# A change to a kernel

A Trainium2 kernel in Tile. Each change is traced through the code before it is run; then its result is given, and at the end why.

## The inputs

From the reference program:

~~~python
D_MODEL = 1024
BATCH = 1
SEQ = 512
DEPTH = 2
MIX_WIDTH = D_MODEL // 2
N_BRANCH = 3
A_HEAD_DIM = 64
A_HEADS = MIX_WIDTH // A_HEAD_DIM
A_WIDTH = A_HEADS * A_HEAD_DIM
A_RANK_W = 64
A_RANK_A = 64
A_RANK_G = 128
A_GN_EPS = 64e-5
B_KEY_DIM = 128
B_VAL_DIM = 128
B_HEADS = MIX_WIDTH // B_VAL_DIM
B_WIDTH = B_HEADS * B_VAL_DIM
B_CHUNK = 64
C_HEAD_DIM = 64
C_HEADS = MIX_WIDTH // C_HEAD_DIM
C_KV_HEADS = 2
C_WIDTH = C_HEADS * C_HEAD_DIM
IDX_HEADS = 4
IDX_DIM = C_HEAD_DIM
TOPK_MAX = 256
Q_BLOCK = 128
ROPE_THETA = 10000.0
D_FF = 2816
CONV_WIDTH = 3
NORM_EPS = 1e-6
A_COLS = 3 * A_WIDTH + A_RANK_W + A_RANK_A + A_RANK_G
B_COLS = 4 * B_WIDTH
C_COLS = C_WIDTH + 2 * C_KV_HEADS * C_HEAD_DIM + IDX_HEADS * IDX_DIM + IDX_DIM + IDX_HEADS
GATE_COLS = N_BRANCH * D_MODEL
IN_COLS = A_COLS + B_COLS + C_COLS + GATE_COLS
kernel_name = 'hybrid_rwkv7_hgrn2_dsa_block'
F32 = jnp.float32
_drawn_inputs = setup_inputs
def setup_inputs(seed: int = 0) -> dict:
    key = jax.random.key(seed)
    ks = iter(jax.random.split(key, 32))
    def nrm(shape, scale):
        return jax.random.normal(next(ks), shape, F32) * scale
    def uni(shape, lo, hi):
        return jax.random.uniform(next(ks), shape, F32, lo, hi)
    f2 = 2 * D_FF
    return {
        'x': nrm((BATCH, SEQ, D_MODEL), 1.0),
        'norm_mix_g': 1.0 + nrm((DEPTH, D_MODEL), 0.02),
        'w_in': nrm((DEPTH, D_MODEL, IN_COLS), D_MODEL ** -0.5),
        'a_mu': uni((DEPTH, A_COLS), 0.0, 1.0),
        'a_w0': uni((DEPTH, A_WIDTH), -5.0, 0.0),
        'a_w_up': nrm((DEPTH, A_RANK_W, A_WIDTH), 0.5 * A_RANK_W ** -0.5),
        'a_a0': nrm((DEPTH, A_WIDTH), 0.5),
        'a_a_up': nrm((DEPTH, A_RANK_A, A_WIDTH), 0.5 * A_RANK_A ** -0.5),
        'a_g_up': nrm((DEPTH, A_RANK_G, A_WIDTH), A_RANK_G ** -0.5),
        'a_k_k': 0.85 + nrm((DEPTH, A_WIDTH), 0.05),
        'a_k_a': 1.0 + nrm((DEPTH, A_WIDTH), 0.05),
        'a_r_k': nrm((DEPTH, A_HEADS, A_HEAD_DIM), 0.1),
        'a_gn_g': 1.0 + nrm((DEPTH, A_WIDTH), 0.02),
        'a_gn_b': nrm((DEPTH, A_WIDTH), 0.02),
        'b_lb_logits': nrm((DEPTH, B_HEADS * B_KEY_DIM), 1.0),
        'b_gn_g': 1.0 + nrm((DEPTH, B_WIDTH), 0.02),
        'w_branch': nrm((DEPTH, N_BRANCH, MIX_WIDTH, D_MODEL), MIX_WIDTH ** -0.5),
        'w_o': nrm((DEPTH, D_MODEL, D_MODEL), D_MODEL ** -0.5),
        'norm_ffn_g': 1.0 + nrm((DEPTH, D_MODEL), 0.02),
        'w_up': nrm((DEPTH, D_MODEL, f2), D_MODEL ** -0.5),
        'conv_w': nrm((DEPTH, CONV_WIDTH, f2), CONV_WIDTH ** -0.5),
        'conv_b': nrm((DEPTH, f2), 0.02),
        'w_down': nrm((DEPTH, D_FF, D_MODEL), D_FF ** -0.5),
        'norm_final_g': 1.0 + nrm((D_MODEL,), 0.02),
    }
def setup_inputs(seed=0):
    import zlib
    import numpy as np
    out = dict(_drawn_inputs(seed))
    spreads = {}
    factors = {'a_w_up': 3.794,
     'a_k_k': 3.387,
     'a_gn_g': 5.715,
     'a_gn_b': 5.148,
     'b_gn_g': 5.258,
     'norm_final_g': 8.461,
     'norm_ffn_g': 5.02,
     'conv_b': 4.824}
    for name, (base, spread) in spreads.items():
        noise = np.random.default_rng([zlib.crc32(name.encode()), seed]).standard_normal(out[name].shape)
        drawn = base * np.exp(spread * noise) if base else spread * noise
        out[name] = __import__('jax').numpy.asarray(drawn.astype(out[name].dtype))
    for name, factor in factors.items():
        out[name] = (out[name] * factor).astype(out[name].dtype)
    return out
~~~

## The kernel

This version passes the check below. Parts that the changes do not touch are left out, as marked.

~~~python
import math
from contextlib import ExitStack, contextmanager
import numpy as np
import concourse.bass as bass
import concourse.tile as tile
from concourse import mybir
from concourse._compat import with_exitstack
F32 = mybir.dt.float32
F32R = mybir.dt.float32r
I32 = mybir.dt.int32
AF = mybir.ActivationFunctionType
ALU = mybir.AluOpType
PSUM = bass.MemoryType.PSUM
P = 128
D = 1024
T = 512
KT = D // P
DEPTH = 2
MW = 512
D_FF = 2816
NF = D_FF // P
A0, B0, C0, G0 = 0, 1792, 3840, 4932
NORM_EPS = 1e-6
A_GN_EPS = 64e-5
CH = 64
NCH = T // CH
NEG = -1e30
FILL = -3e38
SENT = -3.3e38
TOPK = 128
NT, NRAW, NHL, NRT = 48, 3, 2, 3
def schedule(f):
    pt = 5.12
    out = [(0, 10.3, 2 * pt, f["common"]), (10.3, 26, 3 * pt, f["pa"][0])]
    a = 26.0
    for i in range(4):
        out.append((a + 120 * i, a + 120 * (i + 1), PAIR, f["a"][i]))
    c0, c1 = 95.0, 235.0
    out.append((c0, c1, CMIX, f["c"]))
    for i, (b0, b1) in enumerate(((c1, 300), (300, 370), (370, 450), (450, 510))):
        out.append((b0, b1, HEAD, f["b"][i]))
    def fill(t0, t1, *tasks):
        rate = (t1 - t0) / sum(c for c, _ in tasks)
        for c, m in tasks:
            out.append((t0, t0 + c * rate, c, m))
            t0 += c * rate
    pa, pb = [(3 * pt, m) for m in f["pa"]], [(4 * pt, m) for m in f["pb"]]
    fill(a, c0 - 1, (9 * pt, f["pc"]))
    fill(c0, c1 - 1, pa[1], (8 * pt, f["gb"]), pb[0], pa[2])
    fill(c1 + 1, 509, pb[1], pa[3], pb[2], (12 * pt, f["mc"]), pb[3], (8 * pt, f["ga"]))
    fill(511, 560, (4 * pt, f["mb"]), (4 * pt, f["ma"]))
    return out
PAIR, CMIX, HEAD = 64.0, 91.0, 32.0
def shape_constants():
    p = np.arange(P)
    cols, parts = {}, []
    def add(name, a):
        a = np.ascontiguousarray(a, np.float32).reshape(P, -1)
        cols[name] = (sum(x.shape[1] for x in parts), a.shape[1])
        parts.append(a)
    eye = np.eye(P)
    head = (p[:, None] // 64 == p[None, :] // 64).astype(np.float64)
    swap = (p[:, None] == (p[None, :] ^ 32)).astype(np.float64)
    add("ident", eye)
    add("ones", np.ones((P, P)))
# ... lines 66 to 68 left out
    add("center", eye - head / 64)
    s, t = p[:, None] % 64, p[None, :] % 64
    add("gmask", np.where(p[None, :] < 64, s < t, s <= t))
    add("causal_fill", np.where(p[None, :] <= p[:, None], 0.0, FILL))
    add("causal_neg", np.where(p[None, :] <= p[:, None], 0.0, NEG))
    r, c = p[:, None] % 32, np.arange(32)[None, :]
    add("eye32", r == c)
    for m in (1, 2, 4, 8, 16):
        low = (r // (2 * m) == c // (2 * m)) & (r // m % 2 == 1) & (c // m % 2 == 0)
        up = (r // (2 * m) == c // (2 * m)) & (r // m % 2 == 0) & (c // m % 2 == 1)
        add(f"low{m}", low)
        add(f"up{m}", up)
    half = 32
    inv = np.float32(10000.0) ** (-np.arange(half, dtype=np.float32) * np.float32(2.0 / 64))
    ang = np.arange(T, dtype=np.float32)[:, None] * inv[None, :].astype(np.float32)
    cos, sin = np.cos(ang).astype(np.float32).T, np.sin(ang).astype(np.float32).T
    rope = np.stack([cos[p % 32], np.where(p[:, None] % 64 < 32, -1.0, 1.0) * sin[p % 32]])
    return np.concatenate(parts, 1), cols, np.ascontiguousarray(rope, np.float32)
CONST, CCOL, ROPE = shape_constants()
CHEAD = CCOL["swap"][0]
VEC, CONV = {}, 4 * 2 * NF
def _vec_cols():
    at = 0
    for name, n in (("norm_mix_g", 8), ("a_mu", 14), ("a_w0", 4), ("a_a0", 4), ("a_k_k", 4), ("a_k_a", 4),
                    ("a_r_k", 4), ("a_gn_g", 4), ("a_gn_b", 4), ("lb0", 4), ("lb1", 4), ("b_gn_g", 4),
                    ("norm_ffn_g", 8), ("norm_final_g", 8)):
        VEC[name] = (at, n)
        at += n
    return at
NVEC = _vec_cols()
def lay_vectors(g):
    cols = []
    for lay in range(DEPTH):
        rows = {"lb0": g["b_lb_logits"][0], "lb1": g["b_lb_logits"][lay], "norm_final_g": g["norm_final_g"]}
        for name in VEC:
            v = rows[name] if name in rows else g[name][lay]
            cols.append(v.reshape(-1, P).T)
        for j in range(3):
            cols.append(g["conv_w"][lay, j].reshape(-1, P).T)
        cols.append(g["conv_b"][lay].reshape(-1, P).T)
    return np.ascontiguousarray(np.concatenate(cols, 1))
@with_exitstack
def tile_hybrid_trunk(ctx: ExitStack, tc: tile.TileContext, x, vectors, w_in, a_w_up, a_a_up, a_g_up, w_branch, w_o,
                      w_up, w_down, consts, rope_cs, out, taps=None, depth=DEPTH, verbose=False):
    nc = tc.nc
    pe, dve, act, pool = nc.tensor, nc.vector, nc.scalar, nc.gpsimd
    cp = ctx.enter_context(tc.tile_pool(name="cp", bufs=1))
    hp = ctx.enter_context(tc.tile_pool(name="hp", bufs=1))
    wp = ctx.enter_context(tc.tile_pool(name="wp", bufs=2))
    mm = ctx.enter_context(tc.tile_pool(name="mm", bufs=2, space=PSUM))
    lx = [ctx.enter_context(tc.tile_pool(name=f"lx{i}", bufs=3, space=PSUM)) for i in range(2)]
    at = {"main": 0, "feed": -4000000}
    now = ["main"]
    @contextmanager
    def prio(kind):
        at[now[-1]] = tc.cur_priority
        now.append(kind)
        tc.cur_priority = at[kind]
        try:
            yield
        finally:
            at[now.pop()] = tc.cur_priority
            tc.cur_priority = at[now[-1]]
    def bank():
        return mm.tile([P, T], F32, name="acc")
    def lane_bank(i):
        return lambda: lx[i].tile([P, T], F32, name=f"lane{i}")
    mbank = lane_bank(0)
    headsel = None
    def tap(name, ap, lo=None):
        if taps and name in taps:
            nc.sync.dma_start(taps[name], ap)
    cst = cp.tile([P, CONST.shape[1]], F32, name="cst")
    vct = cp.tile([P, vectors.shape[1]], F32, name="vct")
    act.dma_start(cst[:, :CHEAD], consts[:, :CHEAD])
    act.dma_start(vct, vectors)
    act.dma_start(cst[:, CHEAD:], consts[:, CHEAD:])
    def cc(name):
        o, n = CCOL[name]
        return cst[:, o:o + n]
    ident, ones = cc("ident"), cc("ones")
    eps_n, eps_a, one_c = (cc("eps")[:, i:i + 1] for i in range(3))
    upmask = {}
    mk = cp.tile([P, 5, 32], I32, name="upmask")
    for i, m in enumerate((1, 2, 4, 8, 16)):
        dve.tensor_copy(mk[:, i], cc(f"up{m}"))
        upmask[m] = mk[:, i]
    def row_tiles(tag, dt=F32):
        return [hp.tile([P, T], dt, name=f"{tag}{k}") for k in range(KT)]
    h = row_tiles("h")
    for k in range(KT):
        nc.sync.dma_start(h[k], x[k])
    gate_out = [[tc.dram_tile([P, T], F32, name=f"gate{n}_{k}") for k in range(KT)] for n in range(2)]
    hold = [tc.dram_tile([P, T], F32, name=f"hold{k}") for k in range(KT)]
    pbd = [cp.tile([P, 4, P], F32, name=f"pbd{i}") for i in range(2)]
    for t_ in pbd:
        pool.memset(t_, 0.0)
    def rsqrt(y, t, x):
        dve.tensor_scalar(y.bitcast(I32), x.bitcast(I32), 1, None, op0=ALU.logical_shift_right)
        dve.tensor_scalar(y.bitcast(I32), y.bitcast(I32), -1, 0x5f3759df, op0=ALU.mult, op1=ALU.add)
        for _ in range(3):
            dve.tensor_mul(t, y, y)
            dve.scalar_tensor_tensor(t, t, -0.5, x, op0=ALU.mult, op1=ALU.mult)
            dve.scalar_tensor_tensor(y, t, 1.5, y, op0=ALU.add, op1=ALU.mult)
    def group_sums(ps, sq, sel, n):
        for w in range(4):
            pe.matmul(ps[:, n * w:n * w + n], sq[:, w * P:(w + 1) * P], sel, start=True, stop=True)
    def spread(ps, y, n):
        m = P // n
        for w in range(4):
            for i in range(n):
                pe.matmul(ps[m * i:m * i + m, w * P:(w + 1) * P], y[:, n * w + i:n * w + i + 1].to_broadcast([P, m]),
                          ident, start=True, stop=True)
    def split(hi, lo, src, eng=None):
        act.copy(hi, src)
        (eng or pool).tensor_sub(lo, src, hi.bitcast(F32))
    def wload(src):
        kk, n = src.shape[0] // P, src.shape[1]
        with prio("feed"):
            raw = wp.tile([P, 1024], F32, name="wraw", bufs=NRAW)
            vr = views(raw, kk, n)
            nc.sync.dma_start(vr, src.rearrange("(k p) n -> p k n", p=P))
            hi = wp.tile([P, 1024], F32R, name="whi", bufs=NHL)
            lo = wp.tile([P, 1024], F32R, name="wlo", bufs=NHL)
            vh, vl = views(hi, kk, n), views(lo, kk, n)
            split(vh, vl, vr)
        return vh, vl
    def views(t_, kk, n):
        return t_[:, :kk * n].rearrange("p (k n) -> p k n", n=n)
    def big(ps, src, xh, xl, k0=0, first=True, last=True, c0=0, w=None):
        wh, wl = w or wload(src)
        n, kk = ps.shape[0], wh.shape[1]
        for k in range(kk):
            pe.matmul(ps, wh[:, k, c0:c0 + n], xh[k0 + k], start=first and k == 0, stop=False)
            pe.matmul(ps, wh[:, k, c0:c0 + n], xl[k0 + k], start=False, stop=False)
            pe.matmul(ps, wl[:, k, c0:c0 + n], xh[k0 + k], start=False, stop=last and k == kk - 1)
            yield 0.64
    vecs = []
    for lay in range(depth):
        o = lay * (NVEC + CONV)
        vecs.append((vct[:, o:o + NVEC], vct[:, o + NVEC:o + NVEC + CONV].rearrange("p (a b) -> p a b", a=4),
                     cp.tile([P, 64], F32, name=f"vex{lay}")))
    def col(lay, name, i=0):
        o, _ = VEC[name]
        return vecs[lay][0][:, o + i:o + i + 1]
    EX = {}
# ... lines 215 to 217 left out
    def ex(lay, name, i=0):
        o, _ = EX[name]
        return vecs[lay][2][:, o + i:o + i + 1]
    def derive(lay):
        v, _, e = vecs[lay]
        def vv(name):
            o, n = VEC[name]
            return v[:, o:o + n]
        def ee(name):
            o, n = EX[name]
            return e[:, o:o + n]
# ... lines 229 to 234 left out
        if lay > 0:
            d = cp.tile([P, 12], F32, name=f"lbt{lay}")
# ... lines 237 to 246 left out
    class Norm:
        def __init__(self, pool_, lay, name, hh=None, hl=None):
            self.pool, self.lay, self.name, self.hh, self.hl = pool_, lay, name, hh, hl
            self.acc = pool_.tile([P, T], F32, name="nacc", bufs=1)
        def take(self, k):
            g = col(self.lay, self.name, k)
            act.activation(self.hh[k], h[k], AF.Copy, scale=g)
            dve.scalar_tensor_tensor(self.hl[k], h[k], g, self.hh[k].bitcast(F32), op0=ALU.mult, op1=ALU.subtract)
            self.square(k)
        def square(self, k):
            if k == 0:
                act.activation(self.acc, h[k], AF.Square)
            else:
                sq = self.pool.tile([P, T], F32, name="nsq", bufs=2)
                act.activation(sq, h[k], AF.Square)
                dve.tensor_add(self.acc, self.acc, sq)
        def rows(self):
            rb = cp.tile([P, T], F32, name="nrb")
            ss = mbank()
            group_sums(ss, self.acc, ones[:, 0:1], 1)
            st = self.pool.tile([P, 12], F32, name="nst", bufs=1)
            ms, tt, y1 = (st[:, 4 * i:4 * i + 4] for i in range(3))
            dve.tensor_scalar(ms, ss[:, 0:4], 1.0 / D, NORM_EPS, op0=ALU.mult, op1=ALU.add)
            rsqrt(y1, tt, ms)
            ps = mbank()
            spread(ps, y1, 1)
            act.copy(rb, ps)
            self.rb = rb
        def scaled(self, k, u):
            dve.scalar_tensor_tensor(u, h[k], col(self.lay, self.name, k), self.rb, op0=ALU.mult, op1=ALU.mult)
    feed = dict(left=0, src=None, rb=None, tmp=None, then=None)
    def gates(lay, n, dst):
        g0 = G0 + n * D
        for d in range(KT):
            ps = bank()
            yield from big(ps, w_in[lay, :, g0 + d * P:g0 + d * P + P], uh, ul)
            t_ = rp.tile([P, T], F32, name="rt", bufs=NRT)
            with prio("feed"):
                act.activation(t_, ps, AF.Tanh, scale=0.5)
            act.dma_start(dst[d], t_)
    def merge(lay, n, ys, th, mg, done=None):
        g0 = G0 + n * D
        yh, yl = ys()
        if not mg:
            mg.extend(row_tiles("h"))
        for half in range(4):
            w = wload(w_branch[lay, n, :, half * 256:(half + 1) * 256])
            for j in range(2):
                d = half * 2 + j
                t_ = mg[d] if n == 2 else rp.tile([P, T], F32, name="rt", bufs=NRT)
                if th is None:
                    ps = bank()
                    yield from big(ps, w_in[lay, :, g0 + d * P:g0 + d * P + P], uh, ul)
                    with prio("feed"):
                        act.activation(t_, ps, AF.Tanh, scale=0.5)
                else:
                    with prio("feed"):
                        nc.sync.dma_start(t_, th[d])
                ps = bank()
                yield from big(ps, None, yh, yl, c0=j * P, w=w)
                with prio("feed"):
                    dve.scalar_tensor_tensor(t_, t_, 1.0, ps, op0=ALU.add, op1=ALU.mult)
                    if n != 2:
                        dve.tensor_add(mg[d], mg[d], t_)
                    if done:
                        done(d)
    def project(src, use):
        nonlocal uh, ul
        ps = bank()
        n = src.shape[1]
        ps = ps if n == P else ps[:n]
        late = feed["left"] > 0
        if late:
            yield from big(ps, src, *feed["src"])
            feed["left"] -= 1
        else:
            yield from big(ps, src, uh, ul)
        with prio("feed"):
            if late:
                t_ = feed["tmp"]()
                dve.tensor_mul(t_, ps, feed["rb"])
                ps = t_
            r = use(ps)
        if late and feed["left"] == 0:
            uh, ul = feed["then"]()
        return r
    def project_c(lay, st):
        hs = row_tiles("h")
        st.update(q=hs[0:4], kd=[t2(f"ck{i}") for i in range(2)], qi=hs[4:6], kid=hs[6], vn=hs[7],
                  win=mp.tile([P, 4, 4], F32, name="win"))
        cos, sin, swap = t2("cos"), t2("sin"), cc("swap")
        act.dma_start(cos, rope_cs[0])
        act.dma_start(sin, rope_cs[1])
        kid, kd, win = st["kid"], st["kd"], st["win"]
        every, lo_, hi_ = slice(0, P), slice(0, 64), slice(64, P)
        c0 = C0
        def rope(ps, n, outs):
            ts = rp.tile([P, T], F32, name="rt", bufs=NRT)
            act.copy(ts[:n], ps[:n])
            p2_ = bank()
            pe.matmul(p2_[:n], swap[:n, :n], ts[:n], start=True, stop=True)
            a = rp.tile([P, T], F32, name="ra")
            pool.tensor_mul(a[:n], ts[:n], cos[:n])
            dve.tensor_mul(ts[:n], p2_[:n], sin[:n])
            for dst, r in outs:
                dve.tensor_add(dst, a[r], ts[r])
        def index_keys(ps):
            wis = rp.tile([P, T], F32, name="ra")
            act.activation(wis[64:68], ps[64:68], AF.Copy, scale=0.0625)
            pw = bank()
            for tb in range(4):
                pe.transpose(pw[:, 4 * tb:4 * tb + 4], wis[64:68, tb * P:(tb + 1) * P], ident[64:68, 64:68])
            dve.tensor_copy(win, pw[:, 0:16].rearrange("p (b c) -> p b c", b=4))
            rope(ps, 64, [(kid[0:64], lo_), (kid[64:P], lo_)])
        def natural(dst):
            def use(ps):
                vt = rp.tile([P, T], F32, name="rt", bufs=NRT)
                act.copy(vt, ps)
                pv = bank()
                for tb in range(4):
                    pe.transpose(pv[:, tb * P:(tb + 1) * P], vt[:, tb * P:(tb + 1) * P], ident)
                dve.tensor_copy(dst, pv)
            return use
        def cols(o, n=P):
            return w_in[lay, :, c0 + o:c0 + o + n]
        for j in range(2):
            yield from project(cols(768 + P * j), lambda ps: rope(ps, P, [(st["qi"][j], every)]))
        yield from project(cols(1024, 68), index_keys)
        yield from project(cols(512), lambda ps: rope(ps, P, [(kd[0][0:64], lo_), (kd[0][64:P], lo_),
                                                              (kd[1][0:64], hi_), (kd[1][64:P], hi_)]))
        yield from project(cols(640), natural(st["vn"]))
        for j in range(4):
            yield from project(cols(P * j), lambda ps: rope(ps, P, [(st["q"][j], every)]))
    def branch_c(st, mbank, cbank, y):
        s2 = t2
        yh, yl = y
        q, kd, qi, kid, win = st["q"], st["kd"], st["qi"], st["kid"], st["win"]
        vn = st["vn"].rearrange("p (b c) -> p b c", b=4)
        def select(tb):
            S = P * (tb + 1)
            sc = s2("sc")
            for ih in range(4):
# ... lines 389 to 395 left out
                if ih == 0:
                    dve.tensor_scalar_mul(sc[:, :S], rl[:, :S], wc)
                else:
                    dve.scalar_tensor_tensor(sc[:, :S], rl[:, :S], wc, sc[:, :S], op0=ALU.mult, op1=ALU.add)
                yield S * 1.3e-3
            dve.tensor_add(sc[:, S - P:S], sc[:, S - P:S], cc("causal_fill"))
            m8 = mp.tile([P, 8], F32, name="m8")
            for _ in range(TOPK // 8):
# ... lines 404 to 408 left out
        def attend(tb, bias):
            S = P * (tb + 1)
            for kv in range(2):
                pr = [s2("pr") for g in range(4)]
                for g in range(4):
# ... lines 414 to 418 left out
                    st_ = mp.tile([P, 4], F32, name="cst", bufs=4)
# ... lines 420 to 428 left out
                for sb in range(tb + 1):
# ... lines 430 to 433 left out
                    pts = s2("pts")
                    act.copy(pts, pt)
                    for par in range(2):
                        pe.matmul(yp[64 * par:64 * par + 64, :256], vn[:, sb, kv * 64:kv * 64 + 64],
                                  pts[:, par * 256:par * 256 + 256], start=(sb == 0), stop=(sb == tb))
                    yield 0.9
                for i in range(2):
                    split(yh[2 * kv + i][:, tb * P:(tb + 1) * P], yl[2 * kv + i][:, tb * P:(tb + 1) * P],
                          yp[:, i * P:(i + 1) * P], dve)
        bias = cc("causal_neg")
        for tb in range(4):
            nxt = None
            if tb < 3:
                nxt = yield from select(tb + 1)
            yield from attend(tb, bias)
            bias = nxt
    DC = -math.exp(-0.5)
    def shift_mix(lay, mt, dst):
        def use(ps):
            act.activation(dst, ps, AF.Copy, scale=ex(lay, "omu", mt))
            dve.scalar_tensor_tensor(dst[:, 1:], ps[:, :T - 1], col(lay, "a_mu", mt), dst[:, 1:], op0=ALU.mult,
                                     op1=ALU.add)
        return use
    def common_a(lay, st):
        wa, gd = t2("wa"), t2("gd")
        for j, dst in enumerate((wa, gd)):
            yield from project(w_in[lay, :, A0 + 1536 + P * j:A0 + 1664 + P * j], shift_mix(lay, 12 + j, dst))
        act.activation(wa[0:64], wa[0:64], AF.Tanh)
        act.activation(gd, gd, AF.Tanh, scale=0.5)
        dve.tensor_scalar(gd, gd, 0.5, 0.5, op0=ALU.mult, op1=ALU.add)
        st["com"] = (wa, gd)
    def project_a(lay, pr, st):
        ts = []
        for i, nm in enumerate("rkv"):
            c0 = A0 + 512 * i + P * pr
            ts.append(t2(f"a{nm}"))
            yield from project(w_in[lay, :, c0:c0 + P], shift_mix(lay, 4 * i + pr, ts[-1]))
        st["rkv", pr] = ts
    def pair_a(lay, pr, st, lane, mbank, y):
        s2 = t2
        cbank = mbank
        r, k, v = st["rkv", pr]
        wa, gd = st["com"]
        c_ = slice(pr * P, (pr + 1) * P)
        wup = mp.tile([P, 2, P], F32, name="wug", bufs=2)
        with prio("feed"):
            act.dma_start(wup[0:64, 0], a_w_up[lay, :, c_])
            act.dma_start(wup[64:P, 0], a_a_up[lay, :, c_])
            act.dma_start(wup[:, 1], a_g_up[lay, :, c_])
        def ch(t):
            return t.rearrange("p (c t) -> p c t", t=CH)
# ... lines 485 to 498 left out
        gam = mp.tile([P, NCH, CH + 1], F32, name=f"gam{lane}")
# ... lines 500 to 508 left out
        rs = mp.tile([P, 24], F32, name=f"ars{lane}")
# ... lines 510 to 520 left out
        AR = [s2("AR").rearrange("p (c a t) -> p c a t", a=2, t=CH) for _ in range(2)]
        BK = [s2("BK").rearrange("p (c a t) -> p c a t", a=2, t=CH) for _ in range(2)]
# ... lines 523 to 533 left out
        def AR_(rows, c):
            return AR[c // 4][rows, c % 4]
        def BK_(rows, c):
            return BK[c // 4][rows, c % 4]
        def pack(name, n):
            p_ = s2(name).rearrange("p (n c t) -> p n c t", n=2, t=32)
            return [p_[:, i] for i in range(n)]
        (N, U), (Tt, X) = pack("NU", 2), pack("TX", 2)
        L21 = mp.tile([P, NCH, 32], F32, name=f"L21{lane}")
        def half_bank():
            return mbank()[:, :P].rearrange("p (c t) -> p c t", t=32)
        def bc(name):
            return cc(name).unsqueeze(1).to_broadcast([P, 4, 32])
        def quad(fn, n):
            for c in range(4):
                for q in range(4):
                    fn(c, q, slice(32 * q, 32 * q + 32))
                if c % 2:
                    yield n
        def sub(q):
            return slice(64 * (q // 2), 64 * (q // 2) + 64), slice(32 * (q % 2), 32 * (q % 2) + 32)
        for g in range(2):
            cg = slice(4 * g, 4 * g + 4)
            pn = half_bank()
            def f(c, q, o):
                rows, sb = sub(q)
                pe.matmul(pn[o, c], BK[g][rows, c, 0, sb], AR[g][rows, c, 0, sb], start=True, stop=True,
                          tile_position=(rows.start, o.start))
            yield from quad(f, 0.4)
            act.copy(N[:, cg], pn)
            dve.transpose(Tt[:, cg], N[:, cg])
            dve.tensor_mul(Tt[:, cg], Tt[:, cg], bc("low1"))
# ... lines 566 to 574 left out
        for hd in range(2):
            o = slice(64 * hd + 32, 64 * hd + 64)
            act.copy(L21[o], p21[o])
        yield 0.8
        VV = [s2("VV").rearrange("p (c d) -> p c d", c=4) for _ in range(2)]
        BKn = [s2("BKn").rearrange("p (c d) -> p c d", c=4) for _ in range(2)]
        for g in range(2):
            pv = cbank()
            for c in range(4):
                pe.matmul(pv[64:P, c * P:(c + 1) * P], v[:, (4 * g + c) * CH:(4 * g + c + 1) * CH], cc("center"),
                          start=True, stop=True)
            act.copy(VV[g][64:P], pv[64:P].rearrange("p (c d) -> p c d", c=4))
            pb = cbank()
            for c in range(4):
                pe.transpose(pb[:, c * P:(c + 1) * P], BK[g][:, c].rearrange("p a t -> p (a t)"), ident)
            act.copy(BKn[g], pb.rearrange("p (c d) -> p c d", c=4))
            yield 1.5
        Gs = [[s2("Gs").rearrange("p (c d) -> p c d", c=4) for _ in range(2)] for _ in range(2)]
        gmask = cc("gmask").unsqueeze(1).to_broadcast([P, 4, P])
        for hd in range(2):
            rows = slice(64 * hd, 64 * hd + 64)
# ... lines 596 to 608 left out
        LV = s2("LV").rearrange("p (c t) -> p c t", t=CH)
# ... lines 610 to 617 left out
        for m in (2, 4, 8, 16):
# ... lines 619 to 624 left out
            for g in range(2):
                cg = slice(4 * g, 4 * g + 4)
                pt = half_bank()
                yield from quad(lambda c, q, o: pe.matmul(pt[o, c], U[o, 4 * g + c], X[o, 4 * g + c], start=True,
                                                          stop=True, tile_position=(o.start, o.start)), 0.4)
                dve.tensor_add(Tt[:, cg], Tt[:, cg], pt)
# ... lines 631 to 637 left out
        for hd in range(2):
            o = slice(64 * hd, 64 * hd + 32)
            act.copy(X[o], p1[o])
        p2_ = mbank()[:, :256].rearrange("p (c t) -> p c t", t=32)
        for c in range(NCH):
# ... lines 643 to 647 left out
        for hd in range(2):
            lo_, hi_ = slice(64 * hd, 64 * hd + 32), slice(64 * hd + 32, 64 * hd + 64)
            dve.tensor_copy(Uf[lo_, :, 0:32], U[lo_])
            act.copy(Uf[lo_, :, 32:64], p2_[lo_])
            pool.memset(Uf[hi_, :, 0:32], 0.0)
            dve.tensor_copy(Uf[hi_, :, 32:64], U[hi_])
        SS = s2("SS").rearrange("p (c t) -> p c t", t=CH)
        for c in range(NCH):
# ... lines 656 to 659 left out
            else:
# ... lines 661 to 664 left out
                p1s = mp.tile([P, CH], F32, name=f"p1s{lane}")
                dve.tensor_add(p1s, p1[:, :64], LV[:, c])
            for hd in range(2):
# ... lines 668 to 670 left out
                if hd == 0:
                    act.copy(vv[0:64, cc_, rows], sa[0:64, :64])
                else:
                    dve.tensor_copy(vv[0:64, cc_, rows], sa[0:64, :64])
            if c < NCH - 1:
# ... lines 676 to 682 left out
                else:
                    Sg = mp.tile([P, CH], F32, name=f"Sg{lane}")
# ... lines 685 to 687 left out
        Y = mbank()
# ... lines 689 to 702 left out
        rs = mp.tile([P, 24], F32, name=f"ars{lane}")
# ... lines 704 to 707 left out
        yt = s2("yt")
        act.copy(yt, Y)
        dve.tensor_mul(yt, yt, yb)
        dve.tensor_scalar(yt, yt, col(lay, "a_gn_g", pr), col(lay, "a_gn_b", pr), op0=ALU.mult, op1=ALU.add)
# ... lines 712 to 718 left out
    def project_b(lay, hd, st):
        def cols(i):
            return w_in[lay, :, B0 + 512 * i + P * hd:B0 + 512 * i + P * hd + P]
        q, g, vi = t2("bq"), t2("bg"), t2("bvi")
        F, k = t2("bF"), t2("bk")
        def silu(ps):
            act.activation(g, ps, AF.Tanh, scale=0.5)
            dve.scalar_tensor_tensor(g, g, 1.0, ps, op0=ALU.add, op1=ALU.mult)
        def values(ps):
            vt = rp.tile([P, T], F32, name="rt", bufs=NRT)
            act.copy(vt, ps)
            pv = bank()
            for tb in range(4):
                pe.transpose(pv[:, tb * P:(tb + 1) * P], vt[:, tb * P:(tb + 1) * P], ident)
            dve.tensor_copy(vi, pv)
        yield from project(cols(1), lambda ps: gate_b(lay, hd, ps, F, k))
        yield from project(cols(0), lambda ps: act.copy(q, ps))
        yield from project(cols(3), silu)
        yield from project(cols(2), values)
        st["b", hd] = (q, F, k, g, vi.rearrange("p (b c) -> p b c", b=4))
    def gate_b(lay, hd, ps, F, k):
        sp = rp.tile([P, T], F32, name="ra")
# ... lines 741 to 743 left out
        dve.scalar_tensor_tensor(F, ps, 0.0, sp, op0=ALU.min, op1=ALU.subtract)
        dve.scalar_tensor_tensor(k, ps, 0.0, sp, op0=ALU.max, op1=ALU.add)
        if lay == 0:
            act.activation(k, k, AF.Exp, scale=-1.0)
        else:
            act.activation(k, k, AF.Exp, scale=-1.0, bias=ex(lay, "lbm", hd))
            act.activation(sp, F, AF.Abs, bias=ex(lay, "lbd", hd))
# ... lines 751 to 754 left out
    def head_b(lay, hd, st, lane, mbank, y):
        q, F, k, g, vi = st["b", hd]
        s2, cbank = t2, mbank
        pb = pbd[lane]
        def acc32(lhs, rhs):
            ps = mbank()
            for w in range(16):
                o = slice(32 * (w % 4), 32 * (w % 4) + 32)
                pe.matmul(ps[o, 32 * (w // 4):32 * (w // 4) + 32], lhs[:, 32 * w:32 * w + 32],
                          rhs[:, 32 * w:32 * w + 32], start=True, stop=True, tile_position=(0, o.start))
            return ps[:, :P].rearrange("p (w t) -> p w t", t=32)
        d32 = mp.tile([P, 4, 32], F32, name=f"d32{lane}")
        dve.tensor_mul(d32, acc32(k, q), cc("eye32").unsqueeze(1).to_broadcast([P, 4, 32]))
        off1 = off2 = None
        for lv in range(9):
            m = 1 << lv
            nb = T // (2 * m)
            def lu(t):
                tv = t.rearrange("p (b u m) -> p b u m", u=2, m=m)
                return tv[:, :, 0], tv[:, :, 1]
# ... lines 775 to 778 left out
            X, E = s2("bX"), s2("bE")
# ... lines 780 to 783 left out
            if m == 1:
                act.copy(Xl, kl)
            else:
                dve.tensor_sub(El, end, Fl)
                act.activation(El, El, AF.Exp)
# ... lines 789 to 791 left out
            if m <= 16:
                ps = acc32(X, X)
                dve.copy_predicated(d32, upmask[m].unsqueeze(1).to_broadcast([P, 4, 32]), ps)
            elif m == 32:
                ps = mbank()
# ... lines 797 to 804 left out
            elif m == 64:
                ps = mbank()
                for b in range(4):
                    pe.matmul(ps[0:64, 64 * b:64 * b + 64], Xl[:, b], Xu[:, b], start=True, stop=True)
                act.copy(pb[0:64, :, 64:P], ps[0:64, :256].rearrange("p (w t) -> p w t", t=64))
            elif m == 128:
                ps = mbank()
                for b in range(2):
                    pe.matmul(ps[:, P * b:P * b + P], Xl[:, b], Xu[:, b], start=True, stop=True)
                off1 = s2("off1")[:, :256].rearrange("p (w t) -> p w t", t=P)
                act.copy(off1, ps[:, :256].rearrange("p (w t) -> p w t", t=P))
            else:
                ps = mbank()
                for b in range(2):
                    pe.matmul(ps[:, 256 * b:256 * b + 256], Xl[:, 0, b * P:(b + 1) * P], Xu[:, 0], start=True,
                              stop=True)
                off2 = s2("off2").rearrange("p (w t) -> p w t", t=256)
                act.copy(off2, ps.rearrange("p (w t) -> p w t", t=256))
            yield 2.6
        for i in range(4):
            o = slice(32 * i, 32 * i + 32)
            dve.tensor_copy(pb[o, :, o], d32[o])
        ops = cbank()
        def pv(sb, t0, t1, rhs, first=False, last=False):
            pe.matmul(ops[:, t0:t1], vi[:, sb], rhs, start=first, stop=last, skip_group_check=True)
        pv(0, 256, 512, off2[:, 0], first=True)
        pv(1, 256, 512, off2[:, 1])
        pv(0, 128, 256, off1[:, 0])
# ... lines 833 to 839 left out
        rs = mp.tile([P, 12], F32, name=f"brs{lane}")
        dve.tensor_scalar(rs[:, 0:4], ss[:, 0:4], 1.0 / P, NORM_EPS, op0=ALU.mult, op1=ALU.add)
        rsqrt(rs[:, 4:8], rs[:, 8:12], rs[:, 0:4])
        rb = mbank()
        spread(rb, rs[:, 4:8], 1)
        yo = s2("by")
        dve.scalar_tensor_tensor(yo, ops, ex(lay, "bgh", hd), g, op0=ALU.mult, op1=ALU.mult)
        dve.tensor_mul(yo, yo, rb)
        y[hd] = yo
        tap(f"yb{hd}", yo)
        yield 8.0
    def ffn_up(lay, fw, hh, hl, hidden):
        cw = vecs[lay][1]
        def conv(ps, j):
            c = fw.tile([P, T], F32, name="fc", bufs=6)
            act.activation(c, ps, AF.Identity, bias=cw[:, 3, j:j + 1], scale=cw[:, 2, j:j + 1])
            dve.scalar_tensor_tensor(c[:, 1:], ps[:, :T - 1], cw[:, 1, j:j + 1], c[:, 1:], op0=ALU.mult, op1=ALU.add)
            dve.scalar_tensor_tensor(c[:, 2:], ps[:, :T - 2], cw[:, 0, j:j + 1], c[:, 2:], op0=ALU.mult, op1=ALU.add)
            return c
        for jb in range(NF):
            cg = drain(project(w_up[lay, :, jb * P:jb * P + P], lambda ps: conv(ps, jb)))
            act.activation(cg, cg, AF.Silu)
            o = D_FF + jb * P
            cv = drain(project(w_up[lay, :, o:o + P], lambda ps: conv(ps, NF + jb)))
            dve.tensor_mul(cv, cv, cg)
            hh[jb], hl[jb] = hidden(jb)
            split(hh[jb], hl[jb], cv)
    def ffn_down(lay, hh, hl, done):
        for d in range(KT):
            ps = bank()
            for k0, k1 in ((0, 8), (8, 16), (16, NF)):
                drain(big(ps, w_down[lay, k0 * P:k1 * P, d * P:d * P + P], hh, hl, k0=k0, first=k0 == 0,
                          last=k1 == NF))
            dve.tensor_add(h[d], h[d], ps)
            done(d)
    headsel = cc("headsum").rearrange("p (h d) -> p h d", h=2)[:, :, 0]
    def drain(gen):
        while True:
            try:
                next(gen)
            except StopIteration as e:
                return e.value
    def weave(tasks):
        runs = [[t0, i, t1, make, None, 0.0] for i, (t0, t1, cost, make) in enumerate(tasks)]
        costs = [t[2] for t in tasks]
        live = list(runs)
        while live:
            r = min(live, key=lambda x: (x[0], x[1]))
            if r[4] is None:
                r[4] = r[3]()
                r[5] = (r[2] - r[0]) / costs[r[1]]
                r.append(0.0)
            try:
                c = next(r[4])
                r[0] += c * r[5]
                r[6] += c
            except StopIteration:
                live.remove(r)
                if verbose:
                    print("task", r[1], "cost", round(r[6], 2), "given", costs[r[1]])
    def tapped(name):
        if taps and lay == 0 and name in taps:
            for k in range(KT):
                nc.sync.dma_start(taps[name][:, k], h[k])
    uh, ul = row_tiles("uh", F32R), row_tiles("ul", F32R)
    with tc.tile_pool(name="n0", bufs=1) as n0:
        nrm = Norm(n0, 0, "norm_mix_g", uh, ul)
        for k in range(KT):
            nrm.take(k)
        nrm.rows()
    for lay in range(depth):
        with ExitStack() as ls:
            mp = ls.enter_context(tc.tile_pool(name="mp", bufs=1))
            rp = ls.enter_context(tc.tile_pool(name="rp", bufs=1))
            def t2(name, dt=F32):
                return mp.tile([P, T], dt, name=name, tag="t", bufs=NT)
            for k in range(KT):
                act.dma_start(hold[k], h[k])
            us = [t2("us") for _ in range(KT)]
            for k in range(KT):
                nrm.scaled(k, us[k])
            def resplit(us=us):
                a, b = row_tiles("uh", F32R), row_tiles("ul", F32R)
                for k in range(KT):
                    split(a[k], b[k], us[k], dve)
                return a, b
            feed.update(left=5, src=(uh, ul), rb=nrm.rb, tmp=lambda: t2("late"), then=resplit)
            st, ys = {}, {0: {}, 1: {}}
            mg = []
            def pair_tiles():
                return [t2(f"yh{i}", F32R) for i in range(4)], [t2(f"yl{i}", F32R) for i in range(4)]
            def yc():
                if 2 not in ys:
                    ys[2] = pair_tiles()
                return ys[2]
            def yab(n):
                def make():
                    yh, yl = pair_tiles()
                    for i in range(4):
                        split(yh[i], yl[i], ys[n][i])
                    return yh, yl
                return make
            def halve(k):
                if k == 0:
                    st["m"] = row_tiles("uh", F32R), row_tiles("ul", F32R)
                mh, ml = (t_[k] for t_ in st["m"])
                act.activation(mh, mg[k], AF.Copy, scale=0.5)
                dve.scalar_tensor_tensor(ml, mg[k], 0.5, mh.bitcast(F32), op0=ALU.mult, op1=ALU.subtract)
            l0, l1 = lane_bank(0), lane_bank(1)
            weave(schedule(dict(
                common=lambda: common_a(lay, st),
                pa=[lambda i=i: project_a(lay, i, st) for i in range(4)],
                a=[lambda i=i: pair_a(lay, i, st, i % 2, l0, ys[0]) for i in range(4)],
                ga=lambda: gates(lay, 0, gate_out[0]),
                gb=lambda: gates(lay, 1, gate_out[1]),
                pc=lambda: project_c(lay, st),
                c=lambda: branch_c(st, l1, l1, yc()),
                mc=lambda: merge(lay, 2, yc, None, mg),
                pb=[lambda i=i: project_b(lay, i, st) for i in range(4)],
                b=[lambda i=i: head_b(lay, i, st, i % 2, l1, ys[1]) for i in range(4)],
                mb=lambda: merge(lay, 1, yab(1), gate_out[1], mg),
                ma=lambda: merge(lay, 0, yab(0), gate_out[0], mg, halve))))
            if taps and lay == 0:
                nc.sync.dma_start(taps["yc"], ys[2][0][0].bitcast(F32))
        with ExitStack() as fs:
            fb = fs.enter_context(tc.tile_pool(name="fb", bufs=1))
            fw = fs.enter_context(tc.tile_pool(name="fw", bufs=2))
            def hidden(j):
                return fb.tile([P, T], F32R, name=f"hh{j}"), fb.tile([P, T], F32R, name=f"hl{j}")
            mh, ml = st["m"]
            h = row_tiles("h")
            for k in range(KT):
                act.dma_start(h[k], hold[k])
            gh, gl = zip(*(hidden(NF - KT + k) for k in range(KT)))
            nrm = Norm(fw, lay, "norm_ffn_g", gh, gl)
            for d in range(KT):
                ps = bank()
                drain(big(ps, w_o[lay, :, d * P:d * P + P], mh, ml))
                dve.tensor_add(h[d], h[d], ps)
                nrm.take(d)
            tapped("h0a")
            nrm.rows()
            uh, ul = row_tiles("uh", F32R), row_tiles("ul", F32R)
            for k in range(KT):
                u = fw.tile([P, T], F32, name="fu", bufs=2)
                nrm.scaled(k, u)
                split(uh[k], ul[k], u)
            feed.update(left=4, src=(gh, gl), rb=nrm.rb, tmp=lambda: fw.tile([P, T], F32, name="fc", bufs=6),
                        then=lambda: (uh, ul))
            hh, hl = {}, {}
            ffn_up(lay, fw, hh, hl, hidden)
            if lay + 1 < depth:
                gh, gl = row_tiles("uh", F32R), row_tiles("ul", F32R)
                nrm = Norm(fw, lay + 1, "norm_mix_g", gh, gl)
                ffn_down(lay, hh, hl, nrm.take)
                uh, ul = gh, gl
            else:
                nrm = Norm(fw, 0, "norm_final_g")
                ffn_down(lay, hh, hl, nrm.square)
            nrm.rows()
            tapped("h0b")
    with tc.tile_pool(name="op", bufs=1) as op:
        for k in range(KT):
            u = op.tile([P, T], F32, name=f"o{k}")
            nrm.scaled(k, u)
            (nc.sync if k % 2 else act).dma_start(out[k], u)
_INS = ["x", "vectors", "w_in", "a_w_up", "a_a_up", "a_g_up", "w_branch", "w_o", "w_up", "w_down", "consts", "rope"]
def layouts(inputs):
    g = {name: np.asarray(a) for name, a in inputs.items()}
    g["x"] = np.ascontiguousarray(g["x"][0].T).reshape(KT, P, T)
    g["vectors"] = lay_vectors(g)
    g["consts"], g["rope"] = CONST, ROPE
    return {name: np.ascontiguousarray(g[name]) for name in _INS}
def kernel(**inputs):
# ... lines 1014 to 1017 left out
    for name, a in layouts(inputs).items():
        arrays[f"in_{name}_dram"] = a
        args.append(nc.dram_tensor(f"in_{name}_dram", a.shape, mybir.dt.from_np(a.dtype), kind="ExternalInput").ap())
    args.append(nc.dram_tensor("out_dram", (KT, P, T), F32, kind="ExternalOutput").ap())
    with tile.TileContext(nc) as tc:
        tile_hybrid_trunk(tc, *args)
    r = _run(nc, [arrays], core_ids=[0])
    return np.ascontiguousarray(r.results[0]["out_dram"].reshape(1, D, T).transpose(0, 2, 1))
~~~

## The check

Each version is built for the chip and then run in the instruction-level simulator with its race detector on. The run must end, and the outputs must be finite and agree with the reference within bounds. A version can fail by a data race, a semaphore race, a deadlock, NaN or inf, wrong values, a read of memory that it has not written, or a refusal by the build. The simulator fills memory that was never written with NaN and refuses most reads of bytes that still belong to an earlier tile. Tile gives a tile its slot at its first write; tiles of one tag take their slots in the order in which the code first writes them, while other ready work may be reordered; a deadlock over slots is found when the kernel is built.

## Change 1, to the kernel above

~~~diff
--- before.py
+++ after.py
@@ -28,7 +28,7 @@
 FILL = -3e38
 SENT = -3.3e38
 TOPK = 128
-NT, NRAW, NHL, NRT = 48, 3, 2, 3
+NT, NRAW, NHL, NRT = 36, 3, 2, 3
 def schedule(f):
     pt = 5.12
     out = [(0, 10.3, 2 * pt, f["common"]), (10.3, 26, 3 * pt, f["pa"][0])]
~~~

### Trace

1. The diff has one hunk. `NT` goes from 48 to 36, while `NRAW`, `NHL` and `NRT` keep 3, 2, 3. `NT` is read in `t2`: `mp.tile([P, T], dt, name=name, tag="t", bufs=NT)`. Tag "t" of pool `mp` therefore has 36 slots of 2 KiB per partition instead of 48. No shape, index, PSUM bank or operand changes.

2. Space: the pool shrinks by 12 × 2 KiB = 24 KiB per partition, so the build cannot run out of room through this. No instruction is added, so operand legality is unchanged.

3. Could fewer slots give a race or a stale read? Tile orders a new tile's first write after the release of the slot's former tile, and a release depends on all accessors. A shortage makes a write wait and does not make bytes wrong. The question left is whether some wait can never end.

4. Start of a layer: `us` takes 8, `wa` and `gd` 2, `project_a` 0 takes 3, plus rotating `late` tiles. At `feed["left"] == 0` `resplit` reads all of `us`, which frees 8. The peak is about 14, so nothing blocks here.

5. Times from `schedule`: pairs run 26-146, 146-266, 266-386, 386-506. The fill over 95-234 has costs 15.36+40.96+20.48+15.36 = 92.16, rate 1.508: pa1 to 118, gb to 180, pb0 to 211, pa2 to 234. The fill over 236-509 has cost 179.2, rate 1.523: pb1 to 267, pa3 to 291, pb2 to 322, mc to 415, pb3 to 447, ga to 509. Heads run 235-300, 300-370, 370-450, 450-510.

6. Long-lived holders near t = 322, the last tile of pb2:
 - `wa`, `gd`: 2, needed again by pair 3 through `st["com"]`.
 - `yc()` pair tiles: 8, all written in `attend`, last read by `merge(lay, 2, ...)`.
 - results of pairs 0 and 1 in `ys[0]`: 2, read by `yab(0)` after 511 (their assignment is in a left-out line, but `split(yh[i], yl[i], ys[n][i])` needs them).
 - `y[hd] = yo` of head 0: 1.
 - pb1 for running head 1: `bq, bg, bvi, bF, bk`, 5.
 - pb2: 5, held for head 2.
 - pa3: `ar, ak, av`, 3, held for pair 3.
 Sum: 2+8+2+1+5+5+3 = 26.

7. Pair 2 is then 56/120 through, about cost 30 of 64. Printed allocations: `AR` 2, `BK` 2, `NU` 1, `TX` 1, `VV` 2, `BKn` 2, `Gs` 4, `LV` 1, later `SS` 1 and `yt` 1. By the `for m in (2, 4, 8, 16)` loop, `BK` may have died (last readers partly left out). Still needed: `NU` and `TX` in the loop, `VV` (written by `act.copy(vv[0:64, ...])` in the chunk loop), `LV` in `dve.tensor_add(p1s, p1[:, :64], LV[:, c])`; `AR`, `BKn` and `Gs` have chunk or output use in left-out lines. That is 2+1+1+2+2+4+1 = 13, before any tile of the left-out lines among 485-533. Total 39, over 36 and under 48.

8. Can reordering rescue it? Other ready work may move, so a holder is stuck only if its last reader lies behind a later tag-t write. The 8 `yc` tiles look releasable, because `merge` takes no tag-t tile itself with `n == 2`. But it needs `bank()` tiles of tag `acc`, `bufs=2`, first written in code order after pb2's. pb2's `acc` tiles are released only when its `use` writes `bF`, `bk`, `bq`, `bg`, `bvi`, which are tag t. So a block at or before pb2's tiles stops `merge`, and the 8 stay held.

9. Head 1: its five inputs stay until the last of nine levels, each of which asks for `s2("bX")` and `s2("bE")`; blocked likewise. `by` 0 waits for `yab(1)`, which asks for `pair_tiles`. pa3 waits for pair 3, and `wa`/`gd` too. Pair 2's tiles wait for `SS = s2("SS")`, a later tag-t write if the pair is still in the m loop. All holders then wait on writes behind the blocked one, a cycle.

10. Correction to step 7: the exact position of pair 2 at t = 322 depends on yields in left-out lines. The printed ones place the m loop mid-pair (`quad` yields 0.4 twice, per group and level). If `SS` were already placed, the chunk loop could drain and release several slots. The margin of three is therefore not a proof, though the unseen scratch of `pair_a` only adds holders.

11. A second tight spot is t = 180-234: `yc` 8, `ck` 2, `wa`/`gd` 2, the pair 0 result 1, pb0 5, pa2 3, `pr` 4, `pts` 1, the bias about 1: 27, plus pair 1's tiles, up to 13. There too 36 is reached or passed. The 511-560 tail (8+8+4+4) is smaller.

12. Weighing: values and memory stay ordered, so the only fault is slot starvation. Around pb2, with pair 2 mid-way, demand of about 39 exceeds 36 and the strict first-write order on tags t and `acc` blocks the releases. The forecast is a deadlock found when the kernel is built; the residual doubt is the left-out costs.

Verdict before the run: it deadlocks (chance of passing: 17 in 100).

### Result

The version deadlocked.

~~~text
DeadlockException: Deadlock detected!
Tile bE_4467 (needed by I-4468, InstActivation from kernel.py::782) is waiting for a slot of tag 't' of pool 'mp' (bufs=36); all of that tag's slots are held by AR_4207, AR_4208, BKn_4343, BKn_4344, Gs_4444, Gs_4445, NU_4258, TX_4259, VV_4341, VV_4342, ak_4103, ar_3106, ar_4013, av_3424, av_4190, bF_3604, bF_4238, bg_3602, bk_3605, bk_4239, bq_3601, bvi_3603, by_4185, gd_268, km_4097, wa_267, yh0_1346, yh1_1347, yh2_1348, yh3_1349, yl0_1350, yl1_1351, yl2_1352, yl3_1353, yt_1966, yt_3832.
Tile acc_4597 (needed by I-4604, InstMatmult from kernel.py::202) is waiting for a slot of tag 'acc' (without tag= or offset=, a tile's tag is its name) of pool 'mm' (bufs=2); all of that tag's slots are held by acc_4364, acc_4493.
Tile whi_4763 (needed by I-4765, InstTensorCopy from kernel.py::183) is waiting for a slot of tag 'whi' (without tag= or offset=, a tile's tag is its name) of pool 'wp' (bufs=2); all of that tag's slots are held by whi_4600, whi_4756.
Tile wraw_5207 (needed by I-5208, InstDMACopy from kernel.py::190) is waiting for a slot of tag 'wraw' (without tag= or offset=, a tile's tag is its name) of pool 'wp' (bufs=3); all of that tag's slots are held by wraw_4761, wraw_5008, wraw_5200.
If the tiles on a line above must be live at the same time, raise bufs= for their tag or give some of them another tag.
  line 1022, in kernel: with tile.TileContext(nc) as tc:
~~~

## Why change 1 failed

Another version passed the same check. Against the failing version (the hunks that bear on the fault; 9 others are left out):

~~~diff
--- before.py
+++ after.py
@@ -28,11 +28,11 @@
 FILL = -3e38
 SENT = -3.3e38
 TOPK = 128
-NT, NRAW, NHL, NRT = 36, 3, 2, 3
+NT, NRAW, NHL, NRT = 44, 2, 3, 3
 def schedule(f):
     pt = 5.12
     out = [(0, 10.3, 2 * pt, f["common"]), (10.3, 26, 3 * pt, f["pa"][0])]
-    a = 26.0
+    a = 26.5
     for i in range(4):
         out.append((a + 120 * i, a + 120 * (i + 1), PAIR, f["a"][i]))
     c0, c1 = 95.0, 235.0
~~~

The hunk cuts `NT`, the `bufs` of tag `t` in pool `mp`, from 48 to 36. The message lists exactly 36 holders:

- head 1's inputs: `bq_3601`, `bg_3602`, `bvi_3603`, `bF_3604`, `bk_3605` (5)
- pb2's first two: `bF_4238`, `bk_4239`
- pa3's three: `ar_4013`, `ak_4103`, `av_4190`
- the eight `yc()` tiles, `wa`, `gd`, two `yt`, one `by`
- thirteen that likely belong to pair 2: AR 2, BKn 2, Gs 2, NU, TX, VV 2, `ar_3106`, `av_3424`, `km_4097`

5+2+3+8+2+2+1+13 = 36.

Head 1's `X, E = s2("bX"), s2("bE")` then asks for one more, and `bE_4467` waits. By the rule that tiles of one tag are first written in code order, every later tag-t write queues behind it: pb2's remaining tiles, the rest of `Gs`, head 1's later levels. The holders' last readers therefore never run. The `acc`, `whi` and `wraw` waits follow from it (likely through pb2's projection).

In the repair `NT` 44 removes this by giving eight more slots. It cures the shortage and silences nothing. The base kernel was protected by 48.

On a chip. The build stops while the instructions are being ordered, so no program exists and nothing reaches a chip.

The trace in hindsight. Steps 6 to 9 decided it: holders of tag `t` reach the limit around pb2, and code order blocks the releases.

Step 6, "pb2: 5, held for head 2": 2 at the stop, so its sum is 23, not 26. The wait came at head 1's `bE`, before pb2's last tile.

Step 7, "Gs 4" and "LV 1": two Gs, no LV; `ar`, `av` and `km` were held too, so 13 stands by accident, and "Total 39" is 36.

Step 8, "only when its `use` writes": `values` frees its first bank by copying to `vt`, tag `rt`.

Step 11 guessed at a block at 180-234; the build passed that window, and the 44-slot version passes it too. Step 7's position rested on left-out yields and was too late: at the stop pair 2 held two of its four `Gs` and no `LV`, so it stood before the m loop. Its tiles therefore waited first for the rest of `Gs`, not for `SS` from inside that loop as step 9 has it.

To carry over. When `bufs` of a shared tag is cut under interleaved tasks, count the tiles each unfinished task still holds at the next first write. Then check whether any holder's last reader can run without that write and the ones queued behind it in the tag's code order.
